# A change to a kernel

A Trainium2 kernel in raw Bass. Each change is traced through the code before it is run; then its result is given, and at the end why.

## The inputs

From the reference program:

~~~python
D_MODEL = 1024
BATCH = 1
SEQ = 512
DEPTH = 1
GRID_W = 64
N_Q_HEADS = 16
N_KV_HEADS = 4
HEAD_DIM = 64
ROPE_THETA = 10000.0
Q_BLOCK = 128
SSD_EXPAND = 2
D_INNER = SSD_EXPAND * D_MODEL
SSD_HEAD_DIM = 64
N_SSD_HEADS = D_INNER // SSD_HEAD_DIM
N_SSD_GROUPS = 4
D_STATE = 128
D_CONV = 5
CHUNK = 128
D_FF = 4 * D_MODEL
EPS = 1e-6
ATTN_Q_DIM = N_Q_HEADS * HEAD_DIM
ATTN_KV_DIM = N_KV_HEADS * HEAD_DIM
CONV_DIM = D_INNER + 2 * N_SSD_GROUPS * D_STATE
D_IN_PROJ = ATTN_Q_DIM + 2 * ATTN_KV_DIM + CONV_DIM + D_INNER + 2 * N_SSD_HEADS + 2 * D_MODEL
DEPTH_2 = 2
N_A = max(1, DEPTH_2 // 2)
N_B = DEPTH_2 - N_A
D_RNN = 1280
RNN_BLOCKS = 10
RNN_BW = D_RNN // RNN_BLOCKS
CONV_WIDTH = 4
LRU_C = 8.0
N_HEADS = 8
QK_NOPE = 128
QK_ROPE = 64
V_DIM = 128
KV_RANK = 256
Q_RANK = 384
ATTN_SCALE = (QK_NOPE + QK_ROPE) ** -0.5
_drawn_inputs = setup_inputs
def setup_inputs(seed=0):
    out = dict(first_inputs(seed))
    for name, value in second_inputs(seed + 1).items():
        if name != "x":
            out[name + "_2"] = value
    return out
def setup_inputs(seed=0):
    import zlib
    import numpy as np
    out = dict(_drawn_inputs(seed))
    spreads = {}
    factors = {'norm1_w': 8.0,
     'norm2_w': 5.822,
     'q_norm_w': 8.0,
     'k_norm_w': 8.0,
     'conv_b': 8.0,
     'ssd_D': 8.0,
     'ssd_norm_w': 8.0,
     'norm_a_2': 4.027,
     'b_rg_2': 8.0,
     'b_ig_2': 8.0,
     'norm_kv_2': 8.0,
     'kv_norm_2': 8.0,
     'norm_b_2': 8.0,
     'q_norm_2': 8.0,
     'final_norm_2': 2.839}
    for name, (base, spread) in spreads.items():
        noise = np.random.default_rng([zlib.crc32(name.encode()), seed]).standard_normal(out[name].shape)
        drawn = base * np.exp(spread * noise) if base else spread * noise
        out[name] = __import__('jax').numpy.asarray(drawn.astype(out[name].dtype))
    for name, factor in factors.items():
        out[name] = (out[name] * factor).astype(out[name].dtype)
    return out
~~~

## The kernel

This version passes the check below. Parts that the changes do not touch are left out, as marked.

~~~python
from contextlib import ExitStack
import concourse.bass as bass
from concourse import mybir
F32 = mybir.dt.float32
F32R = mybir.dt.float32r
BF16 = mybir.dt.bfloat16
ALU = mybir.AluOpType
ACT = mybir.ActivationFunctionType
AX = mybir.AxisListType.X
P = 128
D_MODEL, SEQ = 1024, 512
N_Q, N_KV, HD = 16, 4, 64
# ... lines 13 to 15 left out
N_HEADS, QK_NOPE, QK_ROPE, V_DIM, KV_RANK, Q_RANK = 8, 128, 64, 128, 256, 384
# ... lines 17 to 19 left out
KT = D_MODEL // P
NCH = SEQ // P
PAIRS = D_INNER // P
PPG = PAIRS // N_GROUPS
# ... lines 24 to 27 left out
RT = D_RNN // P
# ... lines 29 to 34 left out
BPS = 4
SLAB = BPS * P
RAW_RING, RING = 4, 7
POOL_TURN = RAW_RING * RING
AHEAD = RING - 1
# ... lines 40 to 43 left out
for _name, _w in _PRM:
# ... lines 45 to 48 left out
QK = [(kind, t) for t in range(QT) for kind in ("k", "q") if kind == "q" or t < KVT]
# ... lines 50 to 69 left out
def rnn_steps():
    steps = []
# ... lines 72 to 80 left out
def plan():
    order, tiles, at = [], {}, 0
# ... lines 83 to 158 left out
    return tiles, order, at // BPS
TILES, ORDER, N_SLABS = plan()
# ... lines 161 to 164 left out
for _name in TILES:
    _early = _name[0] == "ga" and _name[1] < N_EARLY
    _ring = (0, 1, 7) if _name[0] in MIXER or _early and _name[1] not in EARLY_IN_QK.values() else \
        (1,) if _name == ("ga", N_EARLY - 1) else (0, 1) if _name[0] in NARROW or _early else \
        (3, 4, 5, 6) if _name[:2] == ("vh", 0) else (0, 1) if _name in (("kn", 0), ("gh", 0)) else (7,) if _name == ("qn", 0) else \
        (0, 1, 2) if _name[0] in LATENT else (0, 1, 3, 5, 6) if _name[0] == "ob" else (0, 1, 3, 4, 5, 6)
    _b = _ring[_turn % len(_ring)]
    BANK_OF[_name] = (_b, _used[_b])
# ... lines 173 to 176 left out
NORMS = ([("n1", KT), ("ssd", PAIRS)] + [(name, 1) for name in QK] + [("n2", KT), ("na", KT), ("nkv", KT), ("ckv", CKT), ("cq", CQT), ("fin", KT)])
NORM_AT, STAT_AT, _n = {}, {}, 0
for _j, (_name, _w) in enumerate(NORMS):
    NORM_AT[_name], STAT_AT[_name] = _j, (_n, _w)
    _n += _w
TOKEN_NORMS = [name for name, _ in NORMS if name not in QK_AT]
ROOT_AT = {name: j for j, name in enumerate(TOKEN_NORMS)}
POOLED = {"ssd": PAIRS - 1, "n2": KT - 2, "na": KT - 1, "nkv": KT - 1, "fin": KT - 2}
POOL_AT, SUM_AT, SQ_USED, _p, _s = {}, {}, [], 0, 0
# ... lines 186 to 192 stand in the diff
            _s += 1
            SQ_USED.append(("pe", _s))
# ... lines 195 to 201 stand in the diff
LAST_IN_BANK0 = [n for n in TILES if BANK_OF[n][0] == 0 and n in QK_AT or n == ("ga", N_EARLY - 2) and BANK_OF[n][0] == 0][-1]
LAST_TILE = {}
for _name in TILES:
    _, _at, _b = TILES[_name]
    for _s in range(_at // BPS, (_at + _b - 1) // BPS + 1):
        LAST_TILE[_s] = TILES[_name][0]
class Steps:
    def __init__(self, eng, sem):
        self.eng, self.sem, self.n = eng, sem, 0
# ... lines 211 to 213 left out
    def settle(self):
        self.eng.wait_ge(self.sem, self.n)
def build(nc, d):
    with ExitStack() as ctx:
        stack = [ctx]
        def sb(name, shape, dt=F32):
            return stack[-1].enter_context(nc.sbuf_tensor(name, shape, dt))
        def sem(name):
            return ctx.enter_context(nc.semaphore(name))
        class Arena:
            def __enter__(self):
                stack.append(ExitStack())
# ... lines 226 to 231 left out
        xF = sb("x_stream", [P, KT, SEQ])
        aH, aL = sb("a_hi", [P, KT, SEQ], F32R), sb("a_lo", [P, KT, SEQ], F32R)
# ... lines 234 to 240 left out
        sq = [sb(f"sq{i}", [P, SEQ]) for i in range(2)]
        sq_sum = sb("square_sum", [P, SEQ])
        std, rstd, rs_ssd = sb("std", [P, SEQ]), sb("rstd", [P, SEQ]), sb("rstd_ssd", [P, SEQ])
        roots = sb("roots_by_token", [P, NCH * len(TOKEN_NORMS)])
        ident, trif, trib, ones, blk64 = (cst[:, i * P:(i + 1) * P] for i in range(5))
        identb, mask_kq, mask_qk = (cstb[:, i * P:(i + 1) * P] for i in range(3))
        def col(name, i=0, n=1):
            a = PCOL[name][0] + i
            return prm[:, a:a + n]
        modc, gain1, gain2 = small[:, 0:48], small[:, 48:56], small[:, 56:64]
        csl, cth, eps = small[:, 64:72], small[:, 72:80], small[:, 80:81]
        w05, cwh, hbr = small[:, 82:98], small[:, 98:242], small[:, 242:262]
        nsp, lt = small[:, 262:272], small[:, 272:312]
        nsp2 = lt[:, 0:RT]
        mx = [small[:, 312:316], small[:, 316:320]]
# ... lines 256 to 263 stand in the diff
                Dm = sb("M", [P, 4, SEQ])
                XS = [sb(n, [P, NCH, P]) for n in ("X_state_f", "X_state_b", "X_tok")]
                BF = [sb(f"B_feat{b}", [P, SEQ]) for b in range(2)]
                CF = [sb(f"C_feat{b}", [P, SEQ]) for b in range(2)]
# ... lines 268 to 278 left out
            with Arena():
# ... lines 280 to 288 left out
                std_last = sq_sum
            with Arena():
                cH, cL = sb("c_hi", [P, KT, SEQ], F32R), sb("c_lo", [P, KT, SEQ], F32R)
                piece2 = [sb(f"ada2_piece{b}", [P, ADA_W]) for b in range(2)]
                acc2 = [sb(f"ada2_acc{b}", [P, ADA_W]) for b in range(2)]
# ... lines 294 to 304 left out
        with Arena():
            rope2 = (rs_ssd, rstd)
            turned_q = std
# ... lines 308 to 317 left out
            PT2 = sb("probs2", [P, NCH, SEQ])
            ckf = PT2[:, 0:CQT, :]
        bank = [ctx.enter_context(nc.psum_tensor(f"bank{i}", [P, SEQ], F32)) for i in range(8)]
        PST = bank[2]
# ... lines 322 to 340 stand in the diff
        nfull = sem("normed")
        hiA, hiB, hiC, hiY, hiK, hiX = (sem(f"hi_{n}") for n in "ABCYKX")
        rdyA, rdyB, rdyC, rdyY, rdyK, rdyX = (sem(f"ready_{n}") for n in "ABCYKX")
        dt_turned = sem("dt_turned")
# ... lines 345 to 382 left out
        def gb(name):
            return bank[BANK_OF[name][0]]
# ... lines 385 to 388 left out
        def r32(ap):
            return ap.bitcast(F32)
        block = ctx.enter_context(nc.Block())
        @block.sync
        def _(sp):
# ... lines 394 to 405 stand in the diff
            with sp.Fori(RAW_RING, whole, RAW_RING) as s0:
                for b in range(RAW_RING):
                    sp.wait_ge(lo_done, s0 + (b - RAW_RING + 1))
                    sp.dma_start(raw[b][:, :], d["ws"][bass.ds(s0 + b, 1)].rearrange("o p n -> (o p) n"))\
                        .then_inc(w_in[b], 16)
            for s in range(whole, N_SLABS):
                sp.wait_ge(lo_done, s - RAW_RING + 1)
                sp.dma_start(raw[s % RAW_RING][:, :], d["ws"][s]).then_inc(w_in[s % RAW_RING], 16)
            for m in range(KT):
                sp.wait_ge(fin_ready, m + 1)
                sp.dma_start(d["out"][m], xF[:, m, :]).then_inc(s_out, 16)
            sp.wait_ge(s_out, 16 * KT)
        @block.gpsimd
        def _(pool):
            def fill_attention():
                parts = [(vv[:, :, :, HD:HD + 1], 1.0)]
                parts += [(r32(kH[g][HD:HD + 1, :]), 1.0) for g in range(N_KV)]
                for n, (part, value) in enumerate(parts):
                    nc.gpsimd.memset(part, value).then_inc(fills, 1)
                    pool.wait_ge(fills, n + 1)
            def add_square(norm, k):
                n, step = STAT_AT[norm][0] + k, POOL_AT[norm] + k - 1
# ... lines 428 to 435 stand in the diff
                    first = sq_sum
                nc.gpsimd.tensor_tensor(sq_sum[:, :], first[:, :], sq[n % 2][:, :], ALU.add).then_inc(sq_added, 1)
            squares = {}
            for i in range(1, PAIRS - 1):
                squares.setdefault(slab_of((between(i + 1) or [("so", N_GROUPS - 1, 0)])[0]) + (AHEAD + 1 if i + 1 in LATE_ROUND else 4), []).append(("ssd", i))
            for norm, kind in (("n2", "wo"), ("na", "m2"), ("nkv", "oa"), ("fin", "ob")):
                for m in range(1, POOLED[norm]):
                    tile = (kind, FQ - 1, m) if kind == "m2" else (kind, 1, m) if kind == "oa" else (kind, m)
                    squares.setdefault(min((TILES[tile][1] + TILES[tile][2] - 1) // BPS + RING, N_SLABS), []).append((norm, m))
            def add_probs(h):
# ... lines 446 to 448 left out
                nc.gpsimd.tensor_tensor(den_sum[:, P:SEQ], PT2[:, 0, P:SEQ], PT2[:, 1, P:SEQ], ALU.add).then_inc(den_added, 1)
                for c in range(2, NCH):
                    pool.wait_ge(exp2, NCH * h + c + 1)
                    pool.wait_ge(den_added, (NCH - 1) * h + c - 1)
                    nc.gpsimd.tensor_tensor(den_sum[:, c * P:SEQ], den_sum[:, c * P:SEQ], PT2[:, c, c * P:SEQ], ALU.add)\
                        .then_inc(den_added, 1)
            heads = {}
            for h in range(N_HEADS):
                last = ("gh", h + 2) if h + 2 < N_HEADS else ("qn", min(h + 1, N_HEADS - 1))
                at = (TILES[last][1] + TILES[last][2] - 1) // BPS + (1 if h + 2 < N_HEADS else RAW_RING)
                heads.setdefault(min(at, N_SLABS), []).append(h)
            def rotate(name):
                j = QK_AT[name]
                pool.wait_ge(s_rope, 16)
# ... lines 463 to 467 left out
            def mask_exponents(i):
                for dd in range(2):
                    half, sign = Dm[:, 2 * dd:2 * dd + 2, :].rearrange("p r (c l) -> p (r c) l", c=NCH), 1 - 2 * dd
# ... lines 471 to 486 left out
            for s, end in zip(stops, stops[1:]):
# ... lines 488 to 491 left out
                for norm, k in squares.get(s, ()):
                    add_square(norm, k)
                for h in heads.get(s, ()):
# ... lines 495 to 507 left out
            for norm, k in squares.get(N_SLABS, ()):
                add_square(norm, k)
        @block.scalar
        def _(act):
# ... lines 512 to 514 left out
            def hi_upto(s):
                while state["hi"] <= min(s, N_SLABS - 1):
                    n = state["hi"]
                    act.wait_ge(w_in[n % RAW_RING], 16 * (n // RAW_RING + 1))
                    if n >= RING:
                        act.wait_ge(gemm_done, LAST_TILE.get(n - RING, 0) + 1)
                    A(whi[n % RING][:, :], raw[n % RAW_RING][:, :], ACT.Copy).then_inc(hi_done, 1)
                    state["hi"] += 1
            def tile_in(name):
                hi_upto(slab_of(name) + AHEAD)
                wait_tile(act, name)
            def square(norm, k, src, scale=1.0):
# ... lines 527 to 533 stand in the diff
                A(by_token(norm), PST[:, 0:NCH], ACT.Sqrt, bias=eps, scale=scale).then_inc(std_ready, 1)
            def keep_rows(norm, out):
                act.wait_ge(rows_ready, ROOT_AT[norm] + 1)
                A(out[:, :], PST[:, :], ACT.Copy).then_inc(rows_kept, 1)
# ... lines 538 to 551 stand in the diff
                wait_evac(act, name)
                if q >= 2:
                    act.wait_ge(conv_done, q - 1)
                A(t[2 + q % 2][:, :], t[q % 2][:, :], ACT.Tanh).then_inc(conv_th, 1)
            def gate_early(name):
# ... lines 557 to 564 left out
            inc_evac(A(dtF, gb(("dt",))[0:R2, :], ACT.Copy), ("dt",))
# ... lines 566 to 571 left out
            hi_upto(slab_of(("C", 0)) + AHEAD)
# ... lines 573 to 575 left out
            A(csF, YP[0:R2, :], ACT.Copy).then_inc(cs_sb, 1)
# ... lines 577 to 582 left out
            def load_cs(i):
                src = d["cs"].rearrange("(d h) n -> d h n", d=2)[:, 2 * i:2 * i + 2, :]
                act.dma_start(csB[:, :, :].rearrange("p (d h) n -> p d h n", d=2),
                              src.partition_broadcast(P)).then_inc(csb_in, 16)
# ... lines 587 to 590 left out
            def gated_high(i):
                act.wait_ge(yz_ready, i + 1)
                A(bH[:, i % KT, :], t_yz[i % 2], ACT.Copy, scale=w05[:, i:i + 1]).then_inc(hiB, 1)
                square("ssd", i, t_yz[i % 2], 0.5)
            for i in range(PAIRS):
                g = i // PPG
                if i % PPG == 0:
                    act.wait_ge(bt_done, g + 1)
                    A(BT[:, :, :], STB[:, :], ACT.Copy).then_inc(bt_ev, 1)
# ... lines 600 to 615 left out
                A(XS[2][:, :, :], XT[:, :], ACT.Copy).then_inc(x_kept, 1)
# ... lines 617 to 640 left out
            act.dma_start(rope1[:, :, :], d["rope1"]).then_inc(s_rope, 16)
# ... lines 642 to 648 left out
            def qk_root(name):
                act.wait_ge(stat_mm, SUM_AT[name])
# ... lines 651 to 656 left out
                A(out[:, :], PST[:, :], ACT.Sqrt, bias=eps).then_inc(qk_std, 1)
            def max_row(h):
                act.wait_ge(rows_done, h + 1)
                A(qL[h % Q_RING][HD:HD + 1, :], ROW[0:1, :], ACT.Copy, scale=-1.0).then_inc(row_ready, 1)
            for n, name in enumerate(QK):
# ... lines 662 to 667 left out
                if name == ("q", QT - 3):
                    hi_upto(slab_of(("ga", EARLY_IN_QK[name])) + AHEAD)
# ... lines 670 to 673 left out
                if n == KVT:
                    for c in range(NCH):
# ... lines 676 to 678 left out
                        inc_evac(A(vv[:, c, :, 0:HD], gb(("v", c))[:, 0:N_KV * HD].rearrange("p (g d) -> p g d", g=N_KV),
                                   ACT.Copy), ("v", c))
            def round_pair(u):
                act.wait_ge(turned, u + 1)
                A(bH[:, u, :], OT[:, :], ACT.Copy).then_inc(hiB, 1)
            qk_root(QK[-1])
            for h in range(N_Q):
                for c in range(NCH):
# ... lines 687 to 690 left out
                    if (h, c) == (0, 2):
                        gate_early(("ga", EARLY_IN_QK[QK[-1]]))
                        hi_upto(slab_of(("gs", 0)) + AHEAD)
                    A(PT[:, c, :], S[n % 2][:, :], ACT.Exp, scale=HD ** -0.5).then_inc(exp_done, 1)
                if h % 2 == 0 and h:
                    round_pair(h // 2 - 1)
                if h + 1 < N_Q:
                    max_row(h + 1)
# ... lines 699 to 705 stand in the diff
            ada2_load(KT)
            ada2_load(KT + 1)
            for m in range(KT):
                if m >= 2:
                    act.wait_ge(mrg, m - 1)
# ... lines 711 to 715 left out
                hi_upto(slab_of(("wa", m)) + AHEAD)
                act.wait_ge(mrg, m + 1)
                A(cH[:, m, :], t[4 + m % 2][:, :], ACT.Copy, scale=0.5).then_inc(hiC, 1)
                hi_upto(slab_of(("gs" if m + 1 < N_EARLY else "ga", m + 1) if m + 1 < KT else ("wo", 0)) + AHEAD)
                for p in (KT + 2 * m + 2, KT + 2 * m + 3):
                    if p < ADA_G * KT:
                        ada2_load(p)
            act.dma_start(xF[:, :, :], d["x"]).then_inc(s_x2, 16)
            for m in range(KT):
                hi_upto(slab_of(("wo", m)) + AHEAD)
                wait_evac(act, ("wo", m))
                square("n2", m, xF[:, m, :])
            root("n2", 1.0 / D_MODEL)
            for k in range(KT):
                act.wait_ge(nfull, KT + k + 1)
                A(aH[:, k, :], t[k % 2][:, :], ACT.Identity, bias=modc[:, 3 * KT + k:3 * KT + k + 1]).then_inc(hiA, 1)
            for f in range(FQ):
# ... lines 733 to 740 left out
                for m in range(KT):
                    hi_upto(slab_of(("m2", f, m)) + AHEAD)
                    if f == FQ - 1:
                        wait_evac(act, ("m2", f, m))
                        A(aH[:, m, :], xF[:, m, :], ACT.Copy, scale=col("na", m)).then_inc(hiA, 1)
# ... lines 746 to 749 left out
            def conv_first(n):
# ... lines 751 to 754 left out
                A(xacc[n % XB][:, :], gb(("xb", n))[:, :], ACT.Identity, scale=col("cw2", 3 * RT + n),
                  bias=col("cb2", n)).then_inc(c20, 1)
            def conv_hi(n):
# ... lines 758 to 760 left out
                A(xH[n % XB][:, :], xacc[n % XB][:, :], ACT.Copy).then_inc(hiX, 1)
            def gates(n):
# ... lines 763 to 771 left out
                inc_evac(A(t[4 + n % 2][:, :], gb(("ig", n))[:, :], ACT.Tanh, scale=0.5,
                           bias=hbr[:, RT + n:RT + n + 1]), ("ig", n))
                wait_evac(act, ("rg", n))
                A(t2[:, n, :], t[2][:, :], ACT.Tanh, scale=nsp[:, n:n + 1], bias=nsp[:, n:n + 1]).then_inc(t2_done, 1)
                if n:
                    act.wait_ge(am1_done, n)
                A(t[3][:, :], t[2][:, :], ACT.Exp, scale=nsp2[:, n:n + 1], bias=nsp2[:, n:n + 1]).then_inc(a_exp, 1)
            def roots(first, count):
# ... lines 780 to 788 left out
                for n in range(first, first + count):
                    A(t2[:, n, :], t2[:, n, :], ACT.Identity, bias=ones[:, 0:1]).then_inc(a_full, 1)
# ... lines 791 to 796 left out
            def gate_hi(n):
                act.wait_ge(y2_ready, n + 1)
                dst, ev = (bH[:, n, :], hiB) if n < KT else (yH[n - KT][:, :], hiY)
                A(dst, yF[:, :], ACT.Copy, scale=0.5).then_inc(ev, 1)
# ... lines 801 to 823 left out
            for m in range(KT):
                hi_upto(slab_of(("oa", 1, m)) + AHEAD)
                wait_evac(act, ("oa", 1, m))
                A(aH[:, m, :], xF[:, m, :], ACT.Copy, scale=col("nkv", m)).then_inc(hiA, 1)
# ... lines 828 to 833 left out
            for k in range(KT):
# ... lines 835 to 838 left out
                A(bH[:, k, :], xF[:, k, :], ACT.Copy, scale=col("nb", k)).then_inc(hiB, 1)
# ... lines 840 to 851 left out
            for i in range(CKT):
                act.wait_ge(ck_x, i + 1)
                A(ckH[:, i, :], t[i % 2][:, :], ACT.Copy).then_inc(hiK, 1)
# ... lines 855 to 868 left out
            def key_hi(h):
                tile_in(("kn", h))
                A(knH[h % 2][:, :], gb(("kn", h))[:, :], ACT.Copy).then_inc(kn_hi, 1)
            def query_hi(h):
                tile_in(("qn", h))
                A(qnH[h % 2][:, :], gb(("qn", h))[:, :], ACT.Copy).then_inc(qn_hi, 1)
            def max_row2(h):
                act.wait_ge(rows2, h + 1)
                A(qrL[h % 2][QK_ROPE:QK_ROPE + 1, :], M[0][0:1, :], ACT.Copy, scale=-1.0).then_inc(row2, 1)
            def round_head(h):
                act.wait_ge(yb, h + 1)
                A(aH[:, h, :], t[2][:, :], ACT.Copy, scale=0.5).then_inc(hiA, 1)
            for i in range(CQT):
                act.wait_ge(ck_x, CKT + i + 1)
                A(cqH[:, i, :], t[i % 2][:, :], ACT.Copy).then_inc(hiK, 1)
# ... lines 884 to 918 left out
        def _(pe):
            mm = nc.tensor.matmul
# ... lines 921 to 926 left out
            def weights(name):
                _, at, blocks = TILES[name]
# ... lines 929 to 958 left out
            def in_a(k):
                return aH[:, k, :]
            def in_a_lo(k):
                return aL[:, k, :]
# ... lines 963 to 966 left out
            def sum_squares(src, first, last):
                for c in range(NCH):
                    ins = mm(PST[:, c:c + 1], src[:, c * P:(c + 1) * P], ones[:, 0:1], start=(first and c == 0),
                             stop=(last and c == NCH - 1))
                return ins
            def stat(norm, k):
                n0, w = STAT_AT[norm]
                pooled = POOLED.get(norm, 0)
                if k < pooled:
                    return
                if pooled and k == pooled:
                    pe.wait_ge(sq_added, POOL_AT[norm] + pooled - 1)
                    sum_squares(sq_sum, True, False)
                pe.wait_ge(sq_ready, n0 + k + 1)
                sum_squares(sq[(n0 + k) % 2], k == 0, k == w - 1).then_inc(stat_mm, 1)
            def qk_stat(name):
                n = STAT_AT[name][0]
                pe.wait_ge(sq_ready, n + 1)
# ... lines 985 to 988 left out
                mm(PST[:, :], blk64, sq[n % 2][:, :], start=True, stop=True).then_inc(stat_mm, 1)
            def rows(norm):
                pe.wait_ge(rstd_ready, ROOT_AT[norm] + 1)
                r = by_token(norm)
                for c in range(NCH):
# ... lines 994 to 1010 stand in the diff
                ins = nc.tensor.transpose(XT[:, c * R2:(c + 1) * R2], dtF[:, c * P:(c + 1) * P], ident[0:R2, 0:R2])
            ins.then_inc(dt_turned, 1)
            feature_tile(("B", 0), in_a, in_a_lo)
            feature_tile(("C", 0), in_a, in_a_lo)
            pe.wait_ge(a_ready, 1)
            for c in range(NCH):
                for dd, tri in ((0, trif), (1, trib)):
                    r = slice(dd * N_SSD, (dd + 1) * N_SSD)
                    mm(STB[:, c * R2 + dd * N_SSD:c * R2 + (dd + 1) * N_SSD], tri, aT[:, c, r], start=True, stop=True)
                    mm(YP[r, c * P:(c + 1) * P], aT[:, c, r], tri, start=True, stop=True)
                ins = mm(STF[:, c * R2:(c + 1) * R2], ones, aT[:, c, :], start=True, stop=True)
# ... lines 1022 to 1026 left out
            def mixer_tile(name, mid=None):
# ... lines 1028 to 1030 left out
                half = name[1] % 2 * PPG
                feature_tile(name, lambda k: bH[:, half + k, :], lambda k: bL[:, half + k, :], (rdyB, PPG * name[1]), mid)
            for i in range(PAIRS):
# ... lines 1034 to 1038 left out
                for c in range(NCH):
                    ins = nc.tensor.transpose(XT[:, c * P:(c + 1) * P], xsF[i % 2][:, c * P:(c + 1) * P], ident)
# ... lines 1041 to 1086 left out
            pe.wait_ge(nfull, KT)
# ... lines 1088 to 1117 left out
            def scores(h, c):
# ... lines 1119 to 1127 left out
                mm(S[n % 2][:, :], kH[g][:, w], qL[b][:, :], start=False, stop=True).then_inc(qk_done, 1)
# ... lines 1129 to 1209 left out
            for kind, n in RNN_STEPS:
# ... lines 1211 to 1213 left out
                elif (kind, n) == ("xb", 0):
                    pe.wait_ge(nfull, 2 * KT)
# ... lines 1216 to 1266 left out
            def scores_for_max2(h, i):
# ... lines 1268 to 1284 left out
                mm(M[i % 2][:, w], identb, mask_qk, start=False, stop=True).then_inc(mxd2, 1)
# ... lines 1286 to 1290 left out
            def scores2(h):
                b = h % 2
                pe.wait_ge(row2, h + 1)
                for c in range(NCH):
# ... lines 1295 to 1302 left out
                    mm(S[n % 2][:, w], identb, mask_kq, start=False, stop=True).then_inc(qk2, 1)
            def values2(h, c):
# ... lines 1305 to 1308 left out
                mm(OP[:, q], vm[:, c, h % VHEADS, :], PT2[:, c, q], start=(c == 0), stop=(c == NCH - 1)).then_inc(pv2, 1)
            def denominator(h):
# ... lines 1311 to 1314 left out
                mm(DEN[:, P:SEQ], ones, den_sum[:, P:SEQ], start=True, stop=True).then_inc(den_done, 1)
# ... lines 1316 to 1347 left out
            tile_pair((("ob", 0), ("ob", 1)), in_a, in_a_lo, lambda k: (rdyA, 4 * KT + k + 1))
            for m in range(2, KT):
                feature_tile(("ob", m), in_a, in_a_lo)
                stat("fin", m - 1)
            stat("fin", KT - 1)
            rows("fin")
        @block.vector
        def _(ve):
            v = Steps(ve, v_step)
            V = nc.vector
            ve.wait_ge(s_in, 64)
            v(V.memset(eps, EPS))
            v(V.tensor_scalar(cwh, prm[:, PCOL["cw"][0]:PCOL["cw"][0] + 6 * 24], 0.5, None, ALU.mult))
            v(V.tensor_scalar(w05, col("ssdn", 0, PAIRS), 0.5, None, ALU.mult))
            V.tensor_scalar(hbr, prm[:, PCOL["brg"][0]:PCOL["brg"][0] + 2 * RT], 0.5, None, ALU.mult).then_inc(vec_prep, 1)
            V.scalar_tensor_tensor(lt[:, 0:RT], col("lam", 0, RT), -1.0, col("lam", 0, RT), ALU.mult, ALU.min)\
                .then_inc(lam_e, 1)
# ... lines 1365 to 1392 stand in the diff
            def wait_rows(norm):
                ve.wait_ge(rows_ready, ROOT_AT[norm] + 1)
            def norm_split(n0, gain, hi, lo, hi_sem, hi0, rdy, shift=None):
                def low(k):
                    ve.wait_ge(hi_sem, hi0 + k + 1)
                    if shift is None:
                        ins = V.tensor_tensor(lo[:, k, :], t[k % 2][:, :], r32(hi[:, k, :]), ALU.subtract)
                    else:
                        ins = V.scalar_tensor_tensor(lo[:, k, :], t[k % 2][:, :], shift(k), r32(hi[:, k, :]), ALU.add,
                                                     ALU.subtract)
                    ins.then_inc(rdy, 1)
                for k in range(KT):
                    if k >= 2:
                        low(k - 2)
                        ve.wait_ge(rdy, hi0 + k - 1)
                    V.scalar_tensor_tensor(t[k % 2][:, :], xF[:, k, :], gain(k), PST[:, :], ALU.mult, ALU.mult)\
                        .then_inc(nfull, 1)
                low(KT - 2)
                low(KT - 1)
                ve.wait_ge(rdy, hi0 + KT)
            def gain_low(norm, k, lo, hi, hi_sem, hi0, rdy):
# ... lines 1414 to 1428 stand in the diff
                v(V.reciprocal(p, p))
                v.settle()
                v(V.scalar_tensor_tensor(z, e, 2.0, p, ALU.mult, ALU.mult))
                v.settle()
                v(V.scalar_tensor_tensor(z2, z, 0.25, z, ALU.mult, ALU.mult))
                v.settle()
                v(V.tensor_scalar(p, z2, 1.0 / (2 * LOG_TERMS + 1), None, ALU.mult))
                v.settle()
                for k in range(LOG_TERMS - 1, 0, -1):
                    v(V.scalar_tensor_tensor(p, p, 1.0 / (2 * k + 1), z2, ALU.add, ALU.mult))
                    v.settle()
                v(V.scalar_tensor_tensor(p, p, 1.0, z, ALU.add, ALU.mult))
                v.settle()
            def conv_taps(name):
                q = CONV_AT[name]
                i = {"xs": name[1], "B": 16 + name[1], "C": 20 + name[1]}[name[0]]
                out, src = t[q % 2], gb(name)
                wait_tile(ve, name)
                v(V.tensor_scalar(out[:, :], src[:, :], cwh[:, 2 * 24 + i:2 * 24 + i + 1],
                                  cwh[:, 5 * 24 + i:5 * 24 + i + 1], ALU.mult, ALU.add))
                v.settle()
                for n, j in enumerate((0, 1, 3, 4)):
                    sh = j - 2
                    o = slice(max(0, -sh), SEQ - max(0, sh))
                    s = slice(max(0, sh), SEQ + min(0, sh))
                    ins = V.scalar_tensor_tensor(out[:, o], src[:, s], cwh[:, j * 24 + i:j * 24 + i + 1], out[:, o],
                                                 ALU.mult, ALU.add)
                    if n < 3:
                        v(ins)
                        v.settle()
# ... lines 1459 to 1473 left out
            bias = tbc[:, None, 0:R2].broadcast_to([P, NCH, R2])
# ... lines 1475 to 1492 left out
            V.tensor_tensor(lnCs[:, :, :], csT[:, :, :], lnT[:, :, :], ALU.add).then_inc(lncs_ready, 1)
            ve.wait_ge(decb, 1)
            V.tensor_tensor(dtw[:, :, :], STF[:, 0:NCH * R2].rearrange("p (c r) -> p c r", c=NCH), csT[:, :, :],
                            ALU.add).then_inc(tot_e, 1)
# ... lines 1497 to 1509 left out
            def gated_low(i):
                ve.wait_ge(hiB, i + 1)
                ve.wait_ge(yz_ready, i + 1)
                V.scalar_tensor_tensor(bL[:, i % KT, :], t_yz[i % 2], w05[:, i:i + 1], r32(bH[:, i % KT, :]), ALU.mult,
                                       ALU.subtract).then_inc(rdyB, 1)
            for i in range(PAIRS):
# ... lines 1516 to 1559 left out
                V.tensor_tensor(Dm[:, 0:2, :], Dm[:, 0:2, :], Dm[:, 2:4, :], ALU.add).then_inc(m_ready, 1)
# ... lines 1561 to 1577 left out
                V.scalar_tensor_tensor(yz, yz, col("ssdD", i), YP[:, :], ALU.mult, ALU.add).then_inc(y_ev, 1)
# ... lines 1579 to 1591 left out
            def qk_inverse(name):
                ve.wait_ge(qk_std, QK_AT[name] + 1)
                V.reciprocal(rstd[:, :], std[:, :]).then_inc(qk_inv, 1)
                ve.wait_ge(qk_inv, QK_AT[name] + 1)
            def half_inverse(name, half):
                ve.wait_ge(qk_std, QK_AT[name] + 1)
                src, w = std_last if name == QK[-1] else std, slice(half * SEQ // 2, (half + 1) * SEQ // 2)
                v(V.reciprocal(rstd[:, w], src[:, w]))
            def turn_k(j):
# ... lines 1601 to 1603 left out
                for hh in range(2):
# ... lines 1605 to 1615 left out
                    V.tensor_tensor(kHL[g][HD:P, :], t[2][0:HD, :], r32(kHL[g][0:HD, :]), ALU.subtract).then_inc(k_ready, 1)
# ... lines 1617 to 1621 left out
            def split_q(h):
# ... lines 1623 to 1629 left out
                V.tensor_tensor(qL[b][0:HD, :], qF[own, u, :], r32(qHH[b][own, :]), ALU.subtract).then_inc(q_ready, 1)
            def share(h):
# ... lines 1632 to 1640 left out
                V.tensor_tensor(out, o[:, :, 0:HD], inv[:, :, None].broadcast_to([P, NCH, HD]), ALU.mult).then_inc(o_ev, 1)
            def split_pair(u):
                ve.wait_ge(hiB, PAIRS + u + 1)
                V.tensor_tensor(bL[:, u, :], OT[:, :], r32(bH[:, u, :]), ALU.subtract).then_inc(rdyB, 1)
# ... lines 1645 to 1685 left out
            for m in range(KT):
# ... lines 1687 to 1701 left out
                V.tensor_tensor(out[:, :], out[:, :], xF[:, m, :], ALU.add).then_inc(mrg, 1)
# ... lines 1703 to 1710 left out
            ve.wait_ge(s_x2, 16)
# ... lines 1712 to 1732 left out
            for f in range(FQ):
                if f == 1:
                    recurrence_rates()
                for m in range(KT):
# ... lines 1737 to 1742 left out
                    V.tensor_tensor(bL[:, m, :], full[:, :], r32(bH[:, m, :]), ALU.subtract).then_inc(rdyB, 1)
# ... lines 1744 to 1751 left out
            ve.wait_ge(rdyA, 3 * KT)
# ... lines 1753 to 1779 left out
            def conv_low(n):
# ... lines 1781 to 1784 left out
                V.tensor_tensor(xL[n % XB][:, :], xacc[n % XB][:, :], r32(xH[n % XB][:, :]), ALU.subtract).then_inc(rdyX, 1)
# ... lines 1786 to 1789 left out
            def decay(n):
                ve.wait_ge(t2_done, n + 1)
                ve.wait_ge(a_exp, n + 1)
                V.scalar_tensor_tensor(t2[:, n, :], t[3][:, :], 1.0, t2[:, n, :], ALU.add, ALU.mult).then_inc(am1_done, 1)
# ... lines 1794 to 1804 left out
            def y_low(n):
# ... lines 1806 to 1812 left out
                V.scalar_tensor_tensor(lo, yF[:, :], 0.5, r32(hi), ALU.mult, ALU.subtract).then_inc(rdy, 1)
# ... lines 1814 to 1866 left out
            def compress(norm, gain, n0, tiles, lo):
                def low(i):
                    ve.wait_ge(hiK, n0 + i + 1)
                    hi = (ckH if lo is ckL else cqH)[:, i, :]
                    V.tensor_tensor(lo[:, i, :], t[i % 2][:, :], r32(hi), ALU.subtract).then_inc(rdyK, 1)
# ... lines 1872 to 1893 left out
            def rope_key():
# ... lines 1895 to 1903 left out
                V.tensor_tensor(krHL[R:P, :], t[0][0:R, :], r32(krHL[0:R, :]), ALU.subtract).then_inc(kr_ready, 1)
# ... lines 1905 to 1929 left out
            def query_rope(h):
# ... lines 1931 to 1938 left out
                V.tensor_tensor(qrL[b][0:R, :], t[0][own, :], r32(qrHH[b][own, :]), ALU.subtract).then_inc(qr_ready, 1)
# ... lines 1940 to 1949 left out
            def split_head(h):
                ve.wait_ge(hiA, 4 * KT + h + 1)
                V.scalar_tensor_tensor(aL[:, h, :], t[2][:, :], 0.5, r32(aH[:, h, :]), ALU.mult, ALU.subtract)\
                    .then_inc(rdyA, 1)
                ve.wait_ge(rdyA, 4 * KT + h + 1)
# ... lines 1955 to 1991 left out
def kernel(x, c, w_ada, b_ada, norm1_w, norm2_w, w_in, q_norm_w, k_norm_w, conv_w, conv_b, A_log, dt_bias, ssd_D,
# ... lines 1993 to 2000 left out
    def arr(a):
        return np.asarray(a, f32)
# ... lines 2003 to 2020 left out
    def matrix(name):
        kind, i = name[0], name[1] if len(name) > 1 else 0
        return {
# ... lines 2024 to 2034 left out
            "qn": lambda: w_uq[:, i, :QK_NOPE], "vh": lambda: w_uv[:, VHEADS * i:VHEADS * (i + 1)].reshape(KV_RANK, VHEADS * V_DIM), "gh": lambda: cols(w_in_b, Q_RANK, i),
            "ob": lambda: cols(w_ob, 0, i)}[kind]()
    stream = np.zeros((P, N_SLABS * SLAB), f32)
    at = 0
    for name, blocks in ORDER:
        if name != "pad":
            w = matrix(name)
            stream[:, at:at + blocks * P] = w.reshape(-1, P, w.shape[1]).transpose(1, 0, 2).reshape(P, -1)
        at += blocks * P
    stream = np.ascontiguousarray(stream.reshape(P, N_SLABS, SLAB).transpose(1, 0, 2))
    def feat(a):
        return arr(a).reshape(-1, P).T
    vectors = {
        "norm1": feat(norm1_w), "norm2": feat(norm2_w), "qn": feat(np.tile(arr(q_norm_w).ravel(), P // HD)),
        "kn": feat(np.tile(arr(k_norm_w).ravel(), P // HD)), "cw": feat(conv_w), "cb": feat(conv_b),
        "ssdD": feat(np.repeat(arr(ssd_D).ravel(), HD)), "ssdn": feat(ssd_norm_w), "na": feat(norm_a_2),
        "cw2": feat(conv_w_2), "cb2": feat(conv_b_2), "brg": feat(b_rg_2), "big": feat(b_ig_2),
        "lam": feat(lru_lambda_2), "nkv": feat(norm_kv_2), "kvn": feat(kv_norm_2), "nb": feat(norm_b_2),
        "qn2": feat(q_norm_2), "fin": feat(final_norm_2), "bada": feat(b_ada), "c": feat(c)}
    prm = np.ascontiguousarray(np.concatenate([vectors[n] for n, _ in _PRM], axis=1))
    r, s = np.arange(P)[:, None], np.arange(P)[None, :]
    blk = (r // HD == s // HD) / HD
    cst = np.concatenate([r == s, r <= s, r >= s, np.ones((P, P)), blk], axis=1).astype(f32)
    cstb = np.concatenate([r == s, np.where(s >= r, 0.0, -1e30), np.where(s <= r, 0.0, -1e30)], axis=1)
    cstb = cstb.astype(ml_dtypes.bfloat16)
    tok = np.arange(SEQ, dtype=f32)
    dim = np.arange(P) % HD
    half = HD // 2
    freq = 10000.0 ** (-2.0 * (dim % half % (half // 2)) / half)
    pos = np.where((dim < half)[:, None], tok[None] // 64, tok[None] % 64)
    ang = (pos.astype(f32) * freq[:, None].astype(f32)).astype(np.float64)
    sign = np.where(dim % half < half // 2, -1.0, 1.0)[:, None]
    rope1 = np.ascontiguousarray(np.stack([np.cos(ang), sign * np.sin(ang)], axis=1).astype(f32))
    dim = np.tile(turn_order, P // QK_ROPE)
    freq = 10000.0 ** (-2.0 * (dim % HR) / QK_ROPE)
# ... lines 2070 to 2080 stand in the diff
         for n, a in inputs.items()}
    d["cs"] = nc.dram_tensor("cs_scratch", (2 * N_SSD, SEQ), F32, kind="Internal").ap()
    d["out"] = nc.dram_tensor("out", (KT, P, SEQ), F32, kind="ExternalOutput").ap()
    build(nc, d)
    res = run_bass_kernel_spmd(nc, [inputs], core_ids=[0])
    out = np.asarray(res.results[0]["out"]).reshape(D_MODEL, SEQ)
    return np.ascontiguousarray(out.T)[None]
~~~

## The check

Each version is built for the chip and then run in the instruction-level simulator with its race detector on. The run must end, and the outputs must be finite and agree with the reference within bounds. A version can fail by a data race, a semaphore race, a deadlock, NaN or inf, wrong values, a read of memory that it has not written, or a refusal by the build. The simulator fills memory that was never written with NaN and refuses most reads of bytes that still belong to an earlier tile. The race detector takes semaphore waits and drains, with what follows from them, as order. Queue order serves between TensorE's matmuls and transposes, except in the row-tile case below; on another engine it does not order a compute instruction's write after an earlier compute instruction's read, whatever the distance. It also counts as data races, when nothing orders them, two engines on one PSUM bank and 32-partition quadrant, reads included; two matmuls from different row tiles of one tiling mode into one bank and quadrant; and two Pool instructions in which different Q7 cores both read or both write the same 16 partitions, the cores being counted from each operand's start partition. A wait on an engine's compute instruction covers its earlier compute instructions. Most reads of SBUF or PSUM bytes last written under another tensor's name are refused, padding included.

## Change 1, to the kernel above

~~~diff
--- before.py
+++ after.py
@@ -186,7 +186,10 @@
 for _name, _w in NORMS:
     POOL_AT[_name] = _p
     for _k in range(_w):
-        if _k < POOLED.get(_name, 0):
+        if _name == "n1":
+            _s += _k == 0
+            SQ_USED.append(("ve", max(_k, 1)))
+        elif _k < POOLED.get(_name, 0):
             _p += _k > 0
             SQ_USED.append(("pool", max(_p, POOL_AT[_name] + 1)))
         else:
@@ -195,7 +198,9 @@
     SUM_AT[_name] = _s
 ADA_W = 2 * D_MODEL
 ADA_G = 3
-ADA_RING = 5
+HALF_W = ADA_W // 2
+ROW_GROUPS = 4
+ROW_W = HALF_W // ROW_GROUPS
 SWAP = [i ^ 16 for i in range(32)]
 def slab_of(name):
     return TILES[name][1] // BPS
@@ -256,8 +261,7 @@
         with Arena():
             ga_early = sb("gates_early", [P, N_EARLY, SEQ])
             with Arena():
-                piece = [sb(f"ada_piece{b}", [P, ADA_W]) for b in range(ADA_RING)]
-                acc = sb("ada_acc", [P, ADA_W])
+                piece = [sb(f"ada_piece{b}", [P, 2, HALF_W]) for b in range(KT)]
             with Arena():
                 csB = sb("cs_rows", [P, 4, SEQ])
                 Ex = sb("C_decayed", [P, 4, SEQ])
@@ -322,19 +326,23 @@
         XT, STF, STB, YP = bank[3:7]
         M, S, OP, DEN = bank[3:5], bank[5:7], bank[7], bank[4]
         ADA = bank[7]
+        MOD_ROWS, MOD_TURNED = bank[3:5], (bank[7], bank[6])
+        mod_rows = std[:, :].rearrange("p (h n) -> p h n", h=2)
         ROW, OQ, OT = bank[0], (bank[7], bank[1]), bank[2]
         zth = [t[4][:, :], t[5][:, :]]
         t_yz = [xsF[0][:, :], xsF[1][:, :]]
-        s_in, s_x, s_rope, s_x2, s_out = sem("inputs_in"), sem("x_in"), sem("rope_in"), sem("x_again"), sem("out_done")
+        s_in, s_x, s_rope, s_x2, s_out = sem("inputs_in"), [sem(f"x_in{b}") for b in range(2)], sem("rope_in"), sem("x_again"), sem("out_done")
         w_in = [sem(f"slab_in{b}") for b in range(RAW_RING)]
         hi_done, lo_done = sem("slab_hi"), sem("slab_lo")
         gemm_done = sem("tile_done")
         evac = [sem(f"tile_evacuated{b}") for b in range(8)]
         v_step, a_step = sem("vector_step"), sem("scalar_step")
         vec_prep = sem("vector_prep")
-        ada_in, ada2_in = ([sem(f"{n}{b}") for b in range(w)] for n, w in (("ada_in", ADA_RING), ("ada2_in", 2)))
+        ada_in, ada2_in = ([sem(f"{n}{b}") for b in range(w)] for n, w in (("ada_in", KT), ("ada2_in", 2)))
         ada_acc, ada_red, mod_ready = sem("ada_added"), sem("ada_reduced"), sem("mod_ready")
-        c_th = sem("silu_c")
+        c_th, c_ready = sem("silu_c"), sem("silu_c_ready")
+        mod_sum, mod_kept, mod_turned, mod1_ready = (sem(n) for n in ("mod1_rows", "mod1_rows_kept", "mod1_turned", "mod1_ready"))
+        n1_added = sem("n1_squares_added")
         sq_ready, stat_mm, std_ready, rstd_ready = sem("square"), sem("square_summed"), sem("std"), sem("rstd")
         rows_ready, rows_kept, qk_std, qk_inv = sem("rstd_rows"), sem("rstd_rows_kept"), sem("qk_std"), sem("qk_rstd")
         sq_added = sem("squares_added")
@@ -394,12 +402,11 @@
             for n, dst in (("prm", prm), ("cst", cst), ("cstb", cstb), ("tb", tbc)):
                 src = d[n].partition_broadcast(P) if n == "tb" else d[n]
                 sp.dma_start(dst[:, :], src).then_inc(s_in, 16)
+            for half in range(2):
+                k = slice(half * KT // 2, (half + 1) * KT // 2)
+                sp.dma_start(xF[:, k, :], d["x"][:, k, :]).then_inc(s_x[half], 16)
             for p in range(KT):
-                if p >= ADA_RING:
-                    sp.wait_ge(ada_acc, p - ADA_RING + 1)
-                sp.dma_start(piece[p % ADA_RING][:, :], d["ada"][p]).then_inc(ada_in[p % ADA_RING], 16)
-                if p == 2:
-                    sp.dma_start(xF[:, :, :], d["x"]).then_inc(s_x, 16)
+                sp.dma_start(piece[p][:, :, :], d["ada"][p].rearrange("p (k n) -> p k n", k=2)).then_inc(ada_in[p], 16)
             for s in range(RAW_RING):
                 sp.dma_start(raw[s][:, :], d["ws"][s]).then_inc(w_in[s], 16)
             whole = (N_SLABS - RAW_RING + 1) // RAW_RING * RAW_RING
@@ -428,8 +435,7 @@
                 pool.wait_ge(sq_ready, n + 1)
                 if k == 1:
                     at = list(POOLED).index(norm)
-                    if at:
-                        pool.wait_ge(stat_mm, SUM_AT[list(POOLED)[at - 1]])
+                    pool.wait_ge(stat_mm, SUM_AT[list(POOLED)[at - 1] if at else "n1"])
                     first = sq[(n - 1) % 2]
                 else:
                     pool.wait_ge(sq_added, step)
@@ -527,7 +533,7 @@
                 n = STAT_AT[norm][0] + k
                 if n >= 2:
                     who, steps = SQ_USED[n - 2]
-                    act.wait_ge(stat_mm if who == "pe" else sq_added, steps)
+                    act.wait_ge({"pe": stat_mm, "pool": sq_added, "ve": n1_added}[who], steps)
                 A(sq[n % 2][:, :], src, ACT.Square, scale=scale).then_inc(sq_ready, 1)
             def root(norm, scale):
                 act.wait_ge(stat_mm, SUM_AT[norm])
@@ -538,14 +544,24 @@
             act.wait_ge(s_in, 64)
             act.wait_ge(vec_prep, 1)
             A(cth, col("c", 0, KT), ACT.Tanh, scale=0.5).then_inc(c_th, 1)
-            act.wait_ge(s_x, 16)
             for k in range(KT):
+                if k % (KT // 2) == 0:
+                    act.wait_ge(s_x[k // (KT // 2)], 16)
                 square("n1", k, xF[:, k, :])
             root("n1", 1.0 / D_MODEL)
-            hi_upto(AHEAD)
+            def keep_mod_rows(half):
+                act.wait_ge(mod_sum, half + 1)
+                A(mod_rows[:, half, :], MOD_ROWS[half][:, 0:ROW_W], ACT.Copy).then_inc(mod_kept, 1)
+            keep_mod_rows(0)
+            hi_upto(0)
+            keep_mod_rows(1)
+            hi_upto(1)
+            act.wait_ge(mod1_ready, 2)
             for k in range(KT):
                 act.wait_ge(nfull, k + 1)
-                A(aH[:, k, :], t[k % 2][:, :], ACT.Identity, bias=modc[:, k:k + 1]).then_inc(hiA, 1)
+                A(aH[:, k, :], xF[:, k, :], ACT.Identity, bias=modc[:, k:k + 1]).then_inc(hiA, 1)
+                if k in (1, 3):
+                    hi_upto(2 + k // 2)
             def conv_act(name):
                 q = CONV_AT[name]
                 tile_in(name)
@@ -699,7 +715,7 @@
             round_pair(QT - 1)
             def ada2_load(p):
                 if p >= KT + 2:
-                    act.wait_ge(ada_acc, p - 1)
+                    act.wait_ge(ada_acc, p - KT - 1)
                 act.dma_start(piece2[p % 2][:, :], d["ada"][p]).then_inc(ada2_in[p % 2], 16)
             act.wait_ge(pv_done, NCH * N_Q)
             act.wait_ge(rope_done, KVT + QT)
@@ -994,17 +1010,41 @@
                     ins = nc.tensor.transpose(PST[:, c * P:(c + 1) * P], r[:, c:c + 1].broadcast_to([P, P]), ident)
                 ins.then_inc(rows_ready, 1)
             def ada_reduce(src, j):
-                pe.wait_ge(ada_acc, KT * (j + 1))
-                if j:
-                    pe.wait_ge(mod_ready, j)
+                pe.wait_ge(ada_acc, KT * j)
+                if j > 1:
+                    pe.wait_ge(mod_ready, j - 1)
                 for b in range(ADA_W // P):
                     ins = mm(ADA[:, b:b + 1], src[:, b * P:(b + 1) * P], ones[:, 0:1], start=True, stop=True)
                 ins.then_inc(ada_red, 1)
+            def mod_piece(p):
+                half, q = p // (KT // 2), p % (KT // 2)
+                pe.wait_ge(ada_in[p], 16)
+                for kk in range(2):
+                    k = 2 * q + kk
+                    for j in range(ROW_GROUPS):
+                        r = slice(j * P // ROW_GROUPS, (j + 1) * P // ROW_GROUPS)
+                        ins = mm(MOD_ROWS[half][r, 0:ROW_W], csl[:, k:k + 1].broadcast_to([P, P // ROW_GROUPS]),
+                                 piece[p][:, kk, j * ROW_W:(j + 1) * ROW_W], start=(k == 0), stop=(k == KT - 1))
+                if q == KT // 2 - 1:
+                    ins.then_inc(mod_sum, 1)
+            def turn_mod_rows(half):
+                pe.wait_ge(mod_kept, half + 1)
+                for b in range(ROW_W // P):
+                    ins = nc.tensor.transpose(MOD_TURNED[half][:, b * P:(b + 1) * P], mod_rows[:, half, b * P:(b + 1) * P], ident)
+                ins.then_inc(mod_turned, 1)
             pe.wait_ge(s_in, 64)
-            for k in range(KT):
-                stat("n1", k)
+            pe.wait_ge(c_ready, 1)
+            mod_piece(0)
+            pe.wait_ge(n1_added, KT - 1)
+            sum_squares(sq_sum, True, True).then_inc(stat_mm, 1)
+            mod_piece(1)
             rows("n1")
-            ada_reduce(acc, 0)
+            mod_piece(2)
+            mod_piece(3)
+            turn_mod_rows(0)
+            for p in range(KT // 2, KT):
+                mod_piece(p)
+            turn_mod_rows(1)
             feature_tile(("dt",), in_a, in_a_lo, (rdyA, 0))
             wait_evac(pe, ("dt",))
             for c in range(NCH):
@@ -1365,28 +1405,24 @@
             ve.wait_ge(c_th, 1)
             v(V.tensor_scalar(csl, cth, 0.5, 0.5, ALU.mult, ALU.add))
             v.settle()
-            v(V.tensor_tensor(csl, csl, col("c", 0, KT), ALU.mult))
-            v.settle()
+            V.tensor_tensor(csl, csl, col("c", 0, KT), ALU.mult).then_inc(c_ready, 1)
+            ve.wait_ge(c_ready, 1)
             def ada_add(p, into):
                 k = p % KT
-                if p < KT:
-                    src = piece[p % ADA_RING]
-                    ve.wait_ge(ada_in[p % ADA_RING], 16 * (p // ADA_RING + 1))
-                else:
-                    src = piece2[p % 2]
-                    ve.wait_ge(ada2_in[p % 2], 16 * ((p - KT) // 2 + 1))
+                src = piece2[p % 2]
+                ve.wait_ge(ada2_in[p % 2], 16 * ((p - KT) // 2 + 1))
                 if k == 0:
                     V.tensor_scalar(into[:, :], src[:, :], csl[:, 0:1], None, ALU.mult).then_inc(ada_acc, 1)
                 else:
-                    ve.wait_ge(ada_acc, p)
+                    ve.wait_ge(ada_acc, p - KT)
                     V.scalar_tensor_tensor(into[:, :], src[:, :], csl[:, k:k + 1], into[:, :], ALU.mult,
                                            ALU.add).then_inc(ada_acc, 1)
             def ada_finish(j):
-                ve.wait_ge(ada_red, j + 1)
+                ve.wait_ge(ada_red, j)
                 w = slice(2 * KT * j, 2 * KT * (j + 1))
                 V.tensor_tensor(modc[:, w], ADA[:, 0:2 * KT], col("bada", 2 * KT * j, 2 * KT), ALU.add)\
                     .then_inc(mod_ready, 1)
-                ve.wait_ge(mod_ready, j + 1)
+                ve.wait_ge(mod_ready, j)
             def inverse(norm):
                 ve.wait_ge(std_ready, ROOT_AT[norm] + 1)
                 V.reciprocal(by_token(norm), by_token(norm)).then_inc(rstd_ready, 1)
@@ -1414,15 +1450,33 @@
                 ve.wait_ge(hi_sem, hi0 + k + 1)
                 V.scalar_tensor_tensor(lo[:, k, :], xF[:, k, :], col(norm, k), r32(hi[:, k, :]), ALU.mult, ALU.subtract)\
                     .then_inc(rdy, 1)
-            for p in range(KT - 1):
-                ada_add(p, acc)
+            for k in range(1, KT):
+                ve.wait_ge(sq_ready, k + 1)
+                if k > 1:
+                    ve.wait_ge(n1_added, k - 1)
+                V.tensor_tensor(sq_sum[:, :], (sq_sum if k > 1 else sq[0])[:, :], sq[k % 2][:, :], ALU.add)\
+                    .then_inc(n1_added, 1)
             inverse("n1")
-            ada_add(KT - 1, acc)
-            ada_finish(0)
+            def first_mod(half):
+                ve.wait_ge(mod_turned, half + 1)
+                w = (1 - half) * KT
+                turned_rows = MOD_TURNED[half][:, 0:ROW_W].rearrange("p (b j r) -> p j b r", j=ROW_GROUPS, r=P // ROW_GROUPS)[:, :, :, 0]
+                V.tensor_tensor(modc[:, w:w + KT].rearrange("p (j b) -> p j b", j=ROW_GROUPS), turned_rows,
+                                col("bada", w, KT).rearrange("p (j b) -> p j b", j=ROW_GROUPS), ALU.add).then_inc(mod1_ready, 1)
+                ve.wait_ge(mod1_ready, half + 1)
+            first_mod(0)
             v(V.scalar_tensor_tensor(gain1, modc[:, KT:2 * KT], 1.0, col("norm1", 0, KT), ALU.add, ALU.mult))
             v.settle()
             wait_rows("n1")
-            norm_split(0, lambda k: gain1[:, k:k + 1], aH, aL, hiA, 0, rdyA, lambda k: modc[:, k:k + 1])
+            for k in range(KT):
+                V.scalar_tensor_tensor(xF[:, k, :], xF[:, k, :], gain1[:, k:k + 1], PST[:, :], ALU.mult, ALU.mult)\
+                    .then_inc(nfull, 1)
+            first_mod(1)
+            for k in range(KT):
+                ve.wait_ge(nfull, k + 1)
+                ve.wait_ge(hiA, k + 1)
+                V.scalar_tensor_tensor(aL[:, k, :], xF[:, k, :], modc[:, k:k + 1], r32(aH[:, k, :]), ALU.add, ALU.subtract)\
+                    .then_inc(rdyA, 1)
             def log1p(e, z, z2, p):
                 v(V.tensor_scalar(p, e, 2.0, None, ALU.add))
                 v.settle()
@@ -2070,11 +2124,12 @@
     ang = (tok[None] * freq[:, None].astype(f32)).astype(f32).astype(np.float64)
     sign = np.where(dim < HR, 1.0, -1.0)[:, None]
     rope2 = np.ascontiguousarray(np.stack([np.cos(ang), sign * np.sin(ang)]).astype(f32))
+    first_mod = arr(w_ada)[0][:, :ADA_W].reshape(KT // 2, 2, P, 2, HALF_W).transpose(3, 0, 2, 1, 4)[::-1]
+    later_mods = arr(w_ada)[0][:, ADA_W:].reshape(KT, P, ADA_G - 1, ADA_W).transpose(2, 0, 1, 3)
     inputs = {
         "prm": prm, "cst": cst, "cstb": cstb, "ws": stream, "rope1": rope1, "rope2": rope2,
         "tb": np.ascontiguousarray(np.concatenate([arr(dt_bias).ravel(), arr(A_log).ravel()])),
-        "ada": np.ascontiguousarray(arr(w_ada)[0].reshape(KT, P, ADA_G, ADA_W).transpose(2, 0, 1, 3)
-                                    .reshape(ADA_G * KT, P, ADA_W)),
+        "ada": np.ascontiguousarray(np.concatenate([first_mod.reshape(KT, P, ADA_W), later_mods.reshape(-1, P, ADA_W)])),
         "x": np.ascontiguousarray(arr(x)[0].T.reshape(KT, P, SEQ).transpose(1, 0, 2))}
     nc = bacc.Bacc("TRN2", target_bir_lowering=False, num_devices=1, dynamic_dma_scratch_size=1024)
     d = {n: nc.dram_tensor(n, a.shape, BF16 if a.dtype != f32 else F32, kind="ExternalInput").ap()
~~~

### Trace

1. Inventory, in diff order.
- `SQ_USED`: n1 squares become ("ve", max(k,1)), and n1 takes one `_s` step in total.
- Constants: `HALF_W`=1024, `ROW_GROUPS`=4, `ROW_W`=256. `ADA_RING` and `acc` go. `piece` becomes 8 tensors [P,2,1024].
- PSUM: `MOD_ROWS` is banks 3 and 4, `MOD_TURNED` is banks 7 and 6. `mod_rows` views `std`.
- Semaphores: `s_x` becomes two, `ada_in` eight. New are `c_ready`, `mod_sum`, `mod_kept`, `mod_turned`, `mod1_ready`, `n1_added`.
- SP: x in two halves, then 8 pieces without waits, then slabs.
- Pool: the first pooled norm waits on `stat_mm`.
- Act: `square` waits through a dict, `keep_mod_rows` is new, `hi_upto` is spread out, and aH is read from xF.
- `ada2_load`, `ada_add`, `ada_reduce`, `ada_finish`: renumbered.
- PE: `mod_piece`, `turn_mod_rows`, one n1 sum.
- Vector: squares summed into `sq_sum`, `first_mod`, xF scaled in place, aL from xF.
- Host: layout of `ada`.

2. Space. The piece arena is 8 x 8 KiB = 64 KiB, against 48 before. The sibling arena with `cH`, `cL`, `piece2`, `acc2` takes 16+16+16+16 = 64 KiB, at the same nesting under `ga_early`. The peak therefore does not rise.

3. Square ring. For n=2, Act waits for SQ_USED[0]=("ve",1); the Vector add k=1 reads sq[0] and sq[1] and makes `n1_added` 1. For n=3 it waits for 1, which is right since sq[1] was also read there. For n=4 it waits for 2, and add k=2 read sq[0]. For n=8 (ssd 0) the wait is 6, for n=9 it is 7; add 7 read sq[1]. Each in-place add waits for `n1_added` k-1, so the same-engine hazard has its semaphore. `sq_ready` still counts 8 for n1.

4. Is `stat_mm` numbered consistently? `_s += _k == 0` gives SUM_AT["n1"]=1, and PE does one `sum_squares(sq_sum, True, True).then_inc(stat_mm, 1)` after `n1_added` reaches 7. Only c=0 has start, which clears the bits of bank 2; columns 1 to 3 are overwritten. Later `SUM_AT` values come from the same counter.

5. Could Pool overwrite `sq_sum` under PE? Its k=1 step for ssd has at=0 and now waits for `stat_mm` 1, after PE's read, itself after all Vector adds. The new wait covers exactly that.

6. Host layout. Rows 1024 = (q 4, kk 2, P) and columns 2048 = (half 2, 1024). The transpose (3,0,2,1,4) gives (half, q, P, kk, n), and [::-1] puts the scale half first. Piece p=0 holds feature blocks 0 and 1 for columns 1024..2047; PE uses `csl[:, k:k+1]` with k=2q+kk. Piece 7 is half 1, q=3, k=6 and 7. The pairs match.

7. `mod_piece` operands. The stationary operand is [P,32] with step 0, the moving one [P,256] fp32, and the output partitions 32j..32j+31 of one bank. Do the four starts at k=0 clear each other? The Trainium skill's PSUM page makes the zero region bank x written quadrant, so each j clears only its own; k=1..7 accumulate. All use K=128, hence one row tile with different column tiles. Output start 96 is among the positions 0/32/64/96 of the TensorE page. Four groups fill all 128 partitions, so Act's copy of [:, 0:256] reads written bytes.

8. Transposes and indices. After the transpose, column b*128 + j*32 + r at partition p holds modulation column j*256 + b*128 + p, that is block 2j+b. `turned_rows` is [P, j 4, b 2], and the output is viewed as "(j b)". For half 0, w=8 fills modc[8:16], used by `gain1`; half 1 fills modc[0:8], the shift. `bada` uses the same w. One operand is in PSUM and one in SBUF, which is legal.

9. Bank conflicts. Act reads bank 3 after `mod_sum` 1 while PE may write bank 4. Bank 4 is read after `mod_sum` 2, while PE waits for `mod_kept` 2. Vector reads bank 7 after `mod_turned` 1; PE then writes banks 4 and 6. When is bank 7 next written? The earliest tile is dt, which waits for `rdyA`, incremented after both `first_mod` calls. The dt transposes into bank 3 and YP in bank 6 follow dt too. Bank 2: root reads it after `stat_mm`, and `rows` waits for `rstd_ready`.

10. xF in place. Vector writes xF after `wait_rows("n1")`. That chain runs rows_ready, rstd_ready, std_ready, and Act's root follows all squares and both `s_x` waits, so Act's reads and the DMAs are ordered before it. Act then reads xF[k] after `nfull` k+1 and `mod1_ready` 2. Vector's aL waits for `nfull` and `hiA` k+1. The values x*gain*rstd + shift are those of the old t path. Does anything need raw x later? `act.dma_start(xF[:, :, :], d["x"])` reloads it before wo. The line adding xF to `out` in the merge has its xF writers left out, but the reload shows xF was already given over to other data by then.

11. The removed final wait on `rdyA` KT. Vector's next tile work goes through dt, which PE finishes only after all eight `rdyA`, and `t` was not touched. The aL reads of xF are thus covered before a later overwrite that follows a tile.

12. Deadlock. PE: piece 0, n1 sum, piece 1, rows, pieces 2 and 3, turn 0, pieces 4 to 7, turn 1. Act: squares, root, keep 0, slab 0, keep 1, slab 1, wait for mod1_ready 2. Vector: adds, inverse, first_mod(0), wait_rows, xF products, first_mod(1). Every wait points to something earlier in these lists. SP's pieces wait for nothing, so slabs 0 to 3 always arrive.

13. Fewer slabs ahead: Act now stops at slab 3 instead of 6. A 64-column dt tile at the front of the stream needs only the first slab or two, and `hi_upto(slab_of(("C", 0)) + AHEAD)` follows before `csF`. Lines 557 to 564, before the dt evacuation, are left out; nothing printed there needs slab 4 sooner.

14. Arena reuse. PE reads the last piece before `mod_turned` 2. Act and Vector pass `mod1_ready` 2, so their writes into csB, Ex and the like come later. Pool's writes there depend on later results; their exact waits are left out.

15. `std` as `mod_rows`: halves 0 and 1 are disjoint, written by Act and read by PE after `mod_kept`. Act's next printed write of `std` comes at the qk roots, long after PE.

16. Later modulation. `ada_acc` now counts from p=8. p=9 waits for 1, p=17 for 9, and p=23 makes 16. `ada2_load(10)` waits for 1, the add of p=8 from piece2[0]; p=23 waits for 14, the add of p=21. `ada_reduce` j=1 waits for 8, j=2 for 16 and `mod_ready` 1. `ada_finish(1)` waits for `ada_red` 1. These agree, provided left-out lines use no old counts.

17. Weighing. No fault was found in the printed lines. The riskiest new access is the in-place write of xF beside Act's reads, closed by `wait_rows("n1")` before it and `act.wait_ge(nfull, k + 1)` after it. What remains is left-out lines with old semaphore counts, or an unseen use of the earlier slab lead. The forecast is a pass.

Verdict before the run: it passes the check (chance of passing: 86 in 100).

### Result

The version passed the check. It also gave the right result on a Trainium2 chip.

## Why change 1 passed

A near version failed with a data race:

~~~text
PsumBankConflict: PSUM bank conflict (core 0): PE WRITE(bank7) and the earlier DVE READ(bank7) both use PSUM bank 7, partitions 0-31, and nothing orders them: the earlier instruction is DVE instruction #16 and engine PE is only synchronized with DVE instructions through #15.
Prior Instruction I-14211 : DVE TensorTensor wait:S[mod1_turned]>=1 out=[dt.float32@small_set+8:[[320, 128], [1, 8]]] in=[dt.float32@bank7_set:[[512, 128], [32, 4], [128, 2]], dt.float32@params_set+319:[[367, 128], [1, 8]]] op=AluOpType.add  update:S[mod1_ready]++1
[cut]
~~~

From that version to this one:

~~~diff
--- before.py
+++ after.py
@@ -327,5 +327,5 @@
         M, S, OP, DEN = bank[3:5], bank[5:7], bank[7], bank[4]
         ADA = bank[7]
-        MOD_ROWS = bank[3:5]
+        MOD_ROWS, MOD_TURNED = bank[3:5], (bank[7], bank[6])
         mod_rows = std[:, :].rearrange("p (h n) -> p h n", h=2)
         ROW, OQ, OT = bank[0], (bank[7], bank[1]), bank[2]
@@ -1031,6 +1031,5 @@
                 pe.wait_ge(mod_kept, half + 1)
                 for b in range(ROW_W // P):
-                    ins = nc.tensor.transpose(ADA[:, half * ROW_W + b * P:half * ROW_W + (b + 1) * P],
-                                              mod_rows[:, half, b * P:(b + 1) * P], ident)
+                    ins = nc.tensor.transpose(MOD_TURNED[half][:, b * P:(b + 1) * P], mod_rows[:, half, b * P:(b + 1) * P], ident)
                 ins.then_inc(mod_turned, 1)
             pe.wait_ge(s_in, 64)
@@ -1462,6 +1461,5 @@
                 ve.wait_ge(mod_turned, half + 1)
                 w = (1 - half) * KT
-                turned_rows = ADA[:, half * ROW_W:(half + 1) * ROW_W].rearrange("p (b j r) -> p j b r", j=ROW_GROUPS,
-                                                                                  r=P // ROW_GROUPS)[:, :, :, 0]
+                turned_rows = MOD_TURNED[half][:, 0:ROW_W].rearrange("p (b j r) -> p j b r", j=ROW_GROUPS, r=P // ROW_GROUPS)[:, :, :, 0]
                 V.tensor_tensor(modc[:, w:w + KT].rearrange("p (j b) -> p j b", j=ROW_GROUPS), turned_rows,
                                 col("bada", w, KT).rearrange("p (j b) -> p j b", j=ROW_GROUPS), ALU.add).then_inc(mod1_ready, 1)
~~~

The place where it could most easily have broken is Vector reading the first turned half of the modulation while PE turns the second.

`first_mod(0)` reads `MOD_TURNED[0]`, bank 7, once `mod_turned` is 1. PE then runs pieces 4 to 7 and `turn_mod_rows(1)`. These wait only for `ada_in`, which comes from DMA, and for `mod_kept` 2, which comes from Act. Nothing printed there makes PE wait for Vector's read. `MOD_ROWS, MOD_TURNED = bank[3:5], (bank[7], bank[6])` removes the need for such a wait: the second turn writes bank 6. In the printed code, bank 7 can be written again only by the dt tile or by PE instructions after it. The dt tile needs `rdyA`, which Vector increments after both `first_mod` calls.

The near version put both halves in `ADA`, bank 7, at columns 0 to 255 and 256 to 511. Its message names a PE write against the DVE TensorTensor that waits for `mod1_turned` >= 1 and updates `mod1_ready`, which is `first_mod(0)`. The PE instruction is not printed; likely it is a transpose of `turn_mod_rows(1)`. Disjoint columns do not help. The message and the Trainium skill's page "PSUM — Partial Sum Buffer" both go by bank and 32-partition quadrant, and that page reports a hardware error for such overlaps. The near version on a chip: not run.

The trace in hindsight. The forecast was right. Step 9 decided it: "Vector reads bank 7 after `mod_turned` 1; PE then writes banks 4 and 6". The near version's fault is absent here for that reason, although step 17 ranked the in-place write of xF as the greater risk.

One statement in step 9 is false: "Act reads bank 3 after `mod_sum` 1 while PE may write bank 4". Pieces 0 to 3 write bank 3, and `turn_mod_rows(0)` waits for `mod_kept` 1 before piece 4 first writes bank 4. Act's read of bank 3 has then ended.

Steps 10, 13, 14 and 16 rested partly on left-out lines: other uses of xF, the need for slabs, Pool's waits in the reused arena, and old semaphore counts. The pass shows no fault from these doubts in the run tested.

To carry over. When a change splits a PE result into two halves so that Vector can read the first while PE makes the second, check the bank and quadrant of each half, not its columns. If they share one, look for a wait of PE on Vector's read.
